# A change to a kernel

A Trainium2 kernel in raw Bass. Each change is traced through the code before it is run; then its result is given, and at the end why.

## The inputs

From the reference program:

~~~python
D_MODEL = 1024
BATCH = 1
SEQ = 512
DEPTH = 2
CTX_LEN = 256
GRID_W = 64
N_MIXERS = 2
N_HEADS = 8
HEAD_DIM = 64
V_DIM = 2 * HEAD_DIM
QK_WIDTH = N_HEADS * 2 * HEAD_DIM
V_WIDTH = N_HEADS * V_DIM
ROPE_THETA = 10000.0
ROPE_PAIRS = HEAD_DIM // 4
N_FOURIER_GROUPS = 4
FOURIER_GROUP = D_MODEL // N_FOURIER_GROUPS
D_FF = 2816
N_MOD = 9
Q_BLOCK = 128
EPS = 1e-6
N_ATTN_LAYERS = (DEPTH + N_MIXERS - 1) // N_MIXERS
N_FOURIER_LAYERS = DEPTH // N_MIXERS
DEPTH_2 = 1
NSA_HEADS = 8
NSA_KV_HEADS = 2
NSA_GROUP = NSA_HEADS // NSA_KV_HEADS
SWA_HEADS = 8
SWA_KV_HEADS = 2
SWA_GROUP = SWA_HEADS // SWA_KV_HEADS
NSA_WIDTH = NSA_HEADS * HEAD_DIM
SWA_WIDTH = SWA_HEADS * HEAD_DIM
NSA_KV_WIDTH = NSA_KV_HEADS * HEAD_DIM
SWA_KV_WIDTH = SWA_KV_HEADS * HEAD_DIM
CMP_LEN = 32
CMP_STRIDE = 16
CMP_HIDDEN = 256
SLC_LEN = 64
SLC_TOPK = 8
NSA_WINDOW = 256
SLC_QUERY_CHUNK = 64
SWA_WINDOW = 128
BAND_BLOCK = 128
N_GROUPS = 4
EXPERTS_PER_GROUP = 8
EXPERT_TOPK = 2
EXPERT_FF = 256
def setup_inputs(seed=0):
    out = dict(first_inputs(seed))
    for name, value in second_inputs(seed + 1).items():
        if name != "x":
            out[name + "_2"] = value
    return out
def setup_inputs(seed=0):
    import zlib
    import numpy as np
    out = dict(_drawn_inputs(seed))
    spreads = {}
    factors = {'attn_q_g': 4.855,
     'attn_k_g': 4.042,
     'attn_lam_q1': 3.201,
     'attn_lam_k1': 3.914,
     'attn_lam_q2': 3.43,
     'attn_lam_k2': 5.482,
     'norm_mix_g_2': 4.053,
     'cmp_pos_k_2': 6.729,
     'b_group_2': 27.456,
     'b_expert_2': 20.81,
     'norm_final_g_2': 8.048,
     'cmp_pos_v_2': 5.382,
     'sinks_2': 8.0,
     'norm_ffn_g_2': 5.878}
    for name, (base, spread) in spreads.items():
        noise = np.random.default_rng([zlib.crc32(name.encode()), seed]).standard_normal(out[name].shape)
        drawn = base * np.exp(spread * noise) if base else spread * noise
        out[name] = jnp.asarray(drawn.astype(out[name].dtype))
    for name, factor in factors.items():
        out[name] = (out[name] * factor).astype(out[name].dtype)
    return out
~~~

## The kernel

This version passes the check below. Parts that the changes do not touch are left out, as marked.

~~~python
from collections import namedtuple
from contextlib import ExitStack
import numpy as np
import concourse.bass as bass
from concourse import mybir
F32 = mybir.dt.float32
F32R = mybir.dt.float32r
ALU = mybir.AluOpType
ACT = mybir.ActivationFunctionType
AX_X = mybir.AxisListType.X
ds = bass.ds
P = 128
D = 1024
KD = D // P
NX = 512
NY = 256
NT = NX + NY
FF = 2816
KF = FF // P
NMOD = 9
EPS = 1e-6
CMP_LEN, CMP_STRIDE, CMP_HIDDEN = 32, 16, 256
# ... lines 23 to 32 left out
HD = 64
# ... lines 34 to 36 left out
SLOT = 2 * KD * P
FF_PARTS = ((6, 6, 6, 4), (12, 10))
class Count:
    def __init__(self, ctx, nc, name):
        self.sem = ctx.enter_context(nc.semaphore(name))
        self.at = 0
class Ring:
    def __init__(self, ctx, nc):
        self.buf = ctx.enter_context(nc.sbuf_tensor("weights", [P, SLOTS, SLOT], F32))
# ... lines 46 to 65 left out
def build(nc, io, ctx):
    def sb(name, shape, at=ctx, dtype=F32):
        return at.enter_context(nc.sbuf_tensor(name, shape, dtype))
    def count(name):
        return Count(ctx, nc, name)
    ring = Ring(ctx, nc)
    ring_at = nc.sbuf_base - SLOTS * SLOT * 4
    ps = ctx.enter_context(nc.psum_tensor("ps", [P, 8, 512], F32))
    xy = sb("xy", [P, KD, NT])
    xy_at = nc.sbuf_base - KD * NT * 4
    ones = sb("ones", [P, P])
    eps = sb("eps", [P, 1])
    mods = [sb(f"mods{i}", [P, NMOD * KD, 2 - i]) for i in range(2)]
# ... lines 79 to 109 left out
    area = (nc.sbuf_base + 63) // 64 * 64
    def placed(name, at, shape, dtype=F32):
# ... lines 112 to 129 left out
    def stage_buffers(tag, which=("big", "work"), own=None):
        nonlocal hbuf, h, big, work, rope, mod_w, cond_row
        own = ExitStack() if own is None else own
# ... lines 133 to 149 left out
    turn_done = [count(f"turned{s}") for s in range(1)]
# ... lines 151 to 153 left out
    mod_landed = [count(f"stage_weights_landed{b}") for b in range(2)]
# ... lines 155 to 193 left out
    fm = {n: count(("mixer_" if n[:3] == "wo_" else "first_") + n) for n in ("scaled", "in_high", "in_low", "w_high",
        "w_low", "product", "evacuated", "head_summed", "head_swapped", "rows_rooted", "rows_ready", "head_turned",
        "head_cos", "head_ready", "head_step", "tables_ready", "v_high", "v_low", "v_product",
        "v_evacuated", "lambda_exp", "scores", "top", "exp", "differences", "turned",
# ... lines 198 to 200 left out
    nm = {n: count("norm_" + n) for n in ("squared", "summed", "sums", "rooted", "spread", "early_high",
                                          "early_low")}
    def clear_squares(vector, cols):
        vector.memset(square_sum[:, 0:cols], 0.0).then_inc(nm["summed"].sem, 1)
    def square_tile(scalar, i, x, cols):
        scalar.wait_ge(nm["summed"].sem, i + (nm["summed"].at + 1))
        scalar.activation(last_square[:, 0:cols], x, ACT.Square).then_inc(nm["squared"].sem, 1)
    def add_square(vector, i, cols):
        vector.wait_ge(nm["squared"].sem, i + (nm["squared"].at + 1))
        vector.wait_ge(nm["summed"].sem, i + (nm["summed"].at + 1))
        vector.tensor_tensor(square_sum[:, 0:cols], square_sum[:, 0:cols], last_square[:, 0:cols], ALU.add)\
            .then_inc(nm["summed"].sem, 1)
    def squares_taken():
        nm["squared"].at += KD
        nm["summed"].at += KD
    def sum_squares(pe, cols, ahead=0):
        pe.wait_ge(nm["summed"].sem, nm["summed"].at + ahead)
        for j in range(cols // P):
            pe.matmul(token_sums[:, j:j + 1], square_sum[:, j * P:(j + 1) * P], ones[:, 0:1], start=(j == 0), stop=False)
        pe.wait_ge(nm["squared"].sem, nm["squared"].at + ahead)
        for j in range(cols // P):
            mm = pe.matmul(token_sums[:, j:j + 1], last_square[:, j * P:(j + 1) * P], ones[:, 0:1], start=False,
                           stop=(j == cols // P - 1))
        mm.then_inc(nm["sums"].sem, 1)
    def keep_busy(pe, n, bank=4):
        for _ in range(n):
            pe.matmul(ps[:, bank, 0:P], ident[:], ident[:], start=True, stop=True)
    def spread_roots(pe, cols):
        keep_busy(pe, 3)
        pe.wait_ge(nm["rooted"].sem, nm["rooted"].at + 2)
        for j in range(cols // P):
            mm = pe.matmul(ps[:, 6 + j // 4, j % 4 * P:(j % 4 + 1) * P], inverse[:, 1, j:j + 1].to_broadcast([P, P]), ident[:],
                           start=True, stop=True)
            if j in (3, cols // P - 1):
                mm.then_inc(nm["spread"].sem, 1)
    def token_roots(scalar, cols):
        scalar.wait_ge(nm["sums"].sem, nm["sums"].at + 1)
        scalar.activation(inverse[:, 0, 0:cols // P], token_sums[:, 0:cols // P], ACT.Sqrt, bias=eps[:, 0:1], scale=1.0 / D)\
            .then_inc(nm["rooted"].sem, 1)
    def invert_roots(vector, cols):
        vector.wait_ge(nm["rooted"].sem, nm["rooted"].at + 1)
        vector.reciprocal(inverse[:, 1, 0:cols // P], inverse[:, 0, 0:cols // P]).then_inc(nm["rooted"].sem, 1)
# ... lines 243 to 283 left out
    def load_mod(sync, i, b, tile, n):
        sync.dma_start(mod_w[b][:, 0:n], io["w_mod"][i, ds(tile, n)].rearrange("a p k -> p a k"))\
            .then_inc(mod_landed[b].sem, 16)
    def sum_mod(vector, i, b, tile, n, landed, sums, conds):
        vector.wait_ge(mod_landed[b].sem, landed)
# ... lines 289 to 299 left out
    def store_mod(vector, i, b, tile, n, sums, conds):
        vector.wait_ge(mod_summed.sem, sums)
        at = ds(tile, n)
        vector.tensor_tensor(mods[i][:, at, 0:conds], mod_sum[:, b, 0:n, 0:conds], bmod[:, at, 0:conds], ALU.add)\
# ... lines 304 to 306 left out
    def gains_of_mods(vector, i, norms, gates):
        for b in range(2):
            vector.wait_ge(mod_used[b].sem, mod_used[b].at)
        for j in norms:
            a = (3 * j + 1) * KD
            n = conds_of(i, 3 * j + 1)
            step(vector.scalar_tensor_tensor(mod_gain[i][:, j, :, 0:n], mods[i][:, a:a + KD, 0:n], 1.0,
                                             normg[:, j * KD:(j + 1) * KD, 0:n], ALU.add, ALU.mult))
        halve(vector, i, gates)
    def halve(vector, i, gates):
        for j in gates:
            g = mods[i][:, j * KD:(j + 1) * KD, 0:conds_of(i, j)]
            step(vector.tensor_scalar(g, g, 0.5, None, ALU.mult))
        steps_done(vector)
# ... lines 321 to 339 stand in the diff
                  3: ((0, 4), (0, 5), (1, 4)), 4: ((0, 6), (0, 7), (1, 5), (1, 6), (1, 7))}
        order = [i for c in range(1, 5) for i in groups[c]]
        done = {i: n + 1 for n, i in enumerate(order)}
        opened = {"pe": turn_done + proj_done + slab_done,
                  "vector": hidden_low + act_done + added + mod_used + [mod_summed],
                  "scalar": raw_done + exp_done + turn_ev}
        for counts in opened.values():
            for c in counts:
                c.at = 1
        z0, h0, j0 = scaled.at, in_high.at, in_low.at
        n0 = list(ring.n)
        x0 = nm["spread"].at
        def bank(c):
            return 5 if c == 0 else 3 + (c - 1) % 2
# ... lines 354 to 360 stand in the diff
        def sync_part(sync):
            sync.dma_start(cond, io["cond_columns"]).then_inc(loaded.sem, 16)
            for i in range(2):
                rows = slice(i * KD // 2, (i + 1) * KD // 2)
                sync.dma_start(xs[:, rows, :], io["xy"][:, rows, :]).then_inc(sm[f"x{i}"].sem, 16)
            mod_part(sync, 1)
            sync.dma_start(chosen, io["condition_rows"]).then_inc(tables.sem, 16)
            sync.dma_start(ident[:], io["ident"]).then_inc(tables.sem, 16)
            sync.dma_start(bmod[:], io["b_mod"][0]).then_inc(small_landed.sem, 16)
# ... lines 370 to 380 stand in the diff
            n = parts[c]
            pe.wait_ge(*part_landed(c))
            if c in (3, 4):
# ... lines 384 to 390 stand in the diff
            pe.wait_ge(sm["line"].sem, turn_of[c])
            for i in range(parts[c] // P):
# ... lines 393 to 404 stand in the diff
            pe.wait_ge(nm["summed"].sem, KD - 2)
            for j in range(NT // P):
                mm = pe.matmul(token_sums[:, j:j + 1], square_sum[:, j * P:(j + 1) * P], ones[:, 0:1], start=False,
                               stop=(j == NT // P - 1))
            mm.then_inc(nm["sums"].sem, 1)
            pe.wait_ge(silu_done.sem, 1)
            product(pe, 1)
            pe.wait_ge(tables.sem, 32)
            pe.wait_ge(nm["rooted"].sem, 2)
            for j in range(NT // P):
                mm = pe.matmul(ps[:, 6 + j // 4, j % 4 * P:(j % 4 + 1) * P], inverse[:, 1, j:j + 1].to_broadcast([P, P]),
                               ident[:], start=True, stop=True)
# ... lines 417 to 424 stand in the diff
            elif k == 3:
                turn(pe, 3)
                product(pe, 4)
            elif k == 4:
                turn(pe, 4)
                product(pe, 0)
            elif k == 5:
                turn(pe, 0)
        def before_second(pe):
            pe.wait_ge(sm["mods"].sem, 13)
        def scalar_part(scalar):
            def take_line(c):
                scalar.wait_ge(sm["product"].sem, turn_of[c])
                scalar.activation(line[c], ps[:, bank(c), 0:parts[c]], ACT.Copy).then_inc(sm["line"].sem, 1)
            def high(c, k):
                a, n = STREAMS[c]
                scalar.wait_ge(scaled.sem, z0 + done[c, k])
                scalar.activation(h_high[:, k, a:a + n], full[:, k, a:a + n], ACT.Identity,
                                  bias=shift[:, k, c:c + 1]).then_inc(in_high.sem, 1)
            for c in opened["scalar"]:
                scalar.sem_inc(c.sem, 1)
            scalar.wait_ge(loaded.sem, 16)
            scalar.activation(cond, cond, ACT.Silu).then_inc(silu_done.sem, 1)
            scalar.wait_ge(const_set.sem, 2)
            scalar.activation(warm[:, 0:1], eps[:], ACT.Sqrt)
            for k in range(KD):
                if k % (KD // 2) == 0:
                    scalar.wait_ge(sm[f"x{k // (KD // 2)}"].sem, 16)
                scalar.activation(squares[:, k, :], xs[:, k, :], ACT.Square).then_inc(nm["squared"].sem, 1)
# ... lines 454 to 481 left out
        def vector_part(vector):
            def take_mods(c):
                vector.wait_ge(sm["turned"].sem, turn_of[c])
                if c == 0:
                    last = MOD_BEFORE[0] - 1
                    vector.tensor_tensor(mods[0][:, last, :], ps[:, bank(0), 0:2], bmod[:, last, :], ALU.add)\
                        .then_inc(sm["mods"].sem, 1)
                    return
                both = ps[:, bank(c), 0:8].rearrange("p (k a c) -> p k a c", k=2, a=2)
                k = 2 * c - 2
                for a in range(2):
                    rows = slice(a * KD + k, a * KD + k + 2)
                    vector.tensor_tensor(mods[0][:, rows, :], both[:, :, a, :], bmod[:, rows, :], ALU.add)\
                        .then_inc(sm["mods"].sem, 1)
                vector.wait_ge(sm["mods"].sem, 3 * c - 1)
                vector.scalar_tensor_tensor(mod_gain[0][:, 0, k:k + 2, :], mods[0][:, KD + k:KD + k + 2, :], 1.0,
                                            normg[:, k:k + 2, :], ALU.add, ALU.mult).then_inc(sm["mods"].sem, 1)
                vector.wait_ge(sm["mods"].sem, 3 * c)
            def scale_in(c, k):
                a, n = STREAMS[c]
                vector.scalar_tensor_tensor(full[:, k, a:a + n], xs[:, k, a:a + n], gain[:, k, c:c + 1], spread_row(c),
                                            ALU.mult, ALU.mult).then_inc(scaled.sem, 1)
            def low(c, k):
# ... lines 505 to 507 left out
                vector.scalar_tensor_tensor(h_low[:, k, a:a + n], full[:, k, a:a + n], shift[:, k, c:c + 1],
                                            h_high[:, k, a:a + n].bitcast(F32), ALU.add, ALU.subtract).then_inc(in_low.sem, 1)
# ... lines 510 to 515 left out
            vector.memset(ones[:], 1.0).then_inc(const_set.sem, 1)
            vector.memset(eps[:], EPS).then_inc(const_set.sem, 1)
            for c in opened["vector"]:
                vector.sem_inc(c.sem, 1)
            for k in range(1, KD - 1):
                vector.wait_ge(nm["squared"].sem, k + 1)
# ... lines 522 to 526 left out
            vector.reciprocal(inverse[:, 1, 0:NT // P], inverse[:, 0, 0:NT // P]).then_inc(nm["rooted"].sem, 1)
            vector.wait_ge(small_landed.sem, 32)
            take_mods(1)
            vector.wait_ge(nm["spread"].sem, x0 + 2)
            for c in range(1, 5):
                if c > 1:
                    take_mods(c)
                if c < 4:
                    chain(groups[c])
            chain(groups[4][0:2])
            take_mods(0)
            chain(groups[4][2:])
        nm["squared"].at += KD
# ... lines 540 to 546 stand in the diff
        return Opening(order, sync_part, sums, before_step, before_second, scalar_part, vector_part)
    def split_ahead(eng, phases, split, item, before=None, early=False, pause=None):
        for j, ph in enumerate(phases):
            turns = ph[1]
            if before is not None:
                before(j)
            if pause is not None and j == len(phases) - 1:
                for t in range(turns):
                    split(ph, t, 1)
                    item(ph, t, 0)
                    pause(2 * t)
                    if t + 1 < turns:
# ... lines 559 to 578 left out
            item(ph, turns - 1, 1)
    STREAMS = ((0, NX), (NX, NY))
    def feed_forward(name, i, cols, gain, shift, gate, nxt, mod=None, opened=None, table=None):
        nonlocal mod_w, cond_row
        tag = f"_{name}_{i}"
        own = ExitStack()
        h_high, h_low = (sb(f"h_{p}{tag}", [P, KD, cols], own, F32R) for p in ("high", "low"))
        scratch = sb("scratch" + tag, [P, 7 * D], own)
        full = scratch[:, 0:KD * cols].rearrange("p (k n) -> p k n", k=KD)
        streams = STREAMS[:2 if cols > NX else 1]
        ns = len(streams)
        cuts = FF_PARTS[2 - ns]
# ... lines 591 to 601 stand in the diff
        phases = []
        n = first = 0
        for c, tiles in enumerate(cuts):
            phases.append(("gate_up", tiles // 2, n, first // 2, tiles, io[name + "_gu"], first, (0, SLOT)))
            n += tiles // 2
            phases.append(("down", dturns, n, c * dturns, tiles, io[name + "_d"], 0, (first * P, (first + tiles) * P)))
            n += dturns
            first += tiles
        slabs_of_slot = n
        n0 = list(ring.n)
        names = (high_done, slab_done, silu_g, act_done, hidden_high, hidden_low, added)
        b0, c0, s0, a0, e0, o0, r0 = ([c.at for c in cs] for cs in names)
        if mod is not None:
            conds, per = 2 - mod, sum(MOD_TURN[mod])
            at = [0, MOD_TURN[mod][0] * D, per * D, (per + conds) * D]
            mod_w = [scratch[:, at[b]:at[b + 1]].rearrange("p (a k) -> p a k", k=D) for b in range(2)]
            cond_row = scratch[:, at[2]:at[3]].rearrange("p (c k) -> p c k", k=D)
            first_tile = 0 if mod else MOD_BEFORE[0]
            w0 = [c.at for c in mod_used]
            l0 = [c.at for c in mod_landed]
# ... lines 622 to 631 left out
        def sum_mod_turn(vector, b, u, first_u, part=sum_mod):
# ... lines 633 to 635 left out
            if part is sum_mod:
                sum_mod(vector, mod, b, u * per + (first_tile + before), n, u * 16 + (l0[b] + 16), sums, c)
            elif part is store_mod:
                store_mod(vector, mod, b, u * per + (first_tile + before), n, sums, c)
            else:
                vector.wait_ge(mod_landed[b].sem, u * 16 + (l0[b] + 16))
# ... lines 642 to 646 left out
        with nc.Block() as block:
            @block.sync
            def _(sync):
# ... lines 650 to 654 left out
                if entry is not None:
                    entry.sync(sync)
                for j, ph in enumerate(phases):
                    kind, turns, n1, turn0 = ph[:4]
                    first = 0
                    if j == 0:
                        first = 1
                        load_slab(ph, 0, 0)
                        if table is not None:
                            sync.dma_start(table[0], table[1].rearrange("p k n -> p (k n)")).then_inc(tables.sem, 16)
                        if mod is not None:
                            sync.wait_ge(in_low.sem, j0 + KD * ns)
                            sync.dma_start(cond_row, io["cond"][:, 0:conds, :]).then_inc(small_landed.sem, 16)
# ... lines 668 to 673 left out
                        if mod is not None:
# ... lines 675 to 677 left out
                    elif mod is not None and (kind == "gate_up" or (mod and j == 1)):
# ... lines 679 to 682 left out
                    with sync.Fori(first, turns - 1) as t:
                        for s in range(2):
                            load_slab(ph, t, s)
                            if mod is not None and kind == "gate_up":
# ... lines 687 to 692 left out
                prefetch(sync, nxt, [n + slabs_of_slot for n in n0])
            @block.tensor
            def _(pe):
                def three(out, w_at, x_at, n, ready=None):
                    for k in range(n):
                        if ready is not None:
# ... lines 699 to 705 left out
                def slab(ph, t, s, first):
# ... lines 707 to 722 left out
                    if kind == "gate_up":
                        pe.wait_ge(act_done[s].sem, t * ns + (a0[s] + turn0 * ns))
                        if side_by_side:
                            for k in range(KD):
                                if entry is not None:
                                    entry.before_step(pe, k)
                                input_ready(k)
                                for j in range(2):
                                    w_at = slice((j * KD + k) * P, (j * KD + k + 1) * P)
                                    out = gate_up(s, j, 0)
                                    pe.matmul(out, w_high[:, s, w_at], h_high[:, k, 0:NX], start=(k == 0), stop=False)
                                    pe.matmul(out, w_high[:, s, w_at], h_low[:, k, 0:NX], start=False, stop=False)
                                    mm = pe.matmul(out, w_low[:, s, w_at], h_high[:, k, 0:NX], start=False,
                                                   stop=(k == KD - 1))
                        for j in range(2):
                            for c, (a, n) in enumerate(streams):
                                if side_by_side and c == 0:
                                    continue
                                mm = three(gate_up(s, j, c), lambda w, k: w[:, s, (j * KD + k) * P:(j * KD + k + 1) * P],
                                           lambda k: (h_high[:, k, a:a + n], h_low[:, k, a:a + n]), KD,
# ... lines 743 to 750 left out
                if entry is not None:
                    entry.sums(pe)
                else:
                    sum_squares(pe, cols)
                    spread_roots(pe, cols)
                    keep_busy(pe, 9)
                for ph in phases:
                    kind, turns, n1, turn0 = ph[:4]
                    for s in range(2):
# ... lines 760 to 763 left out
                        if entry is not None and s == 1 and n1 == 0:
                            entry.before_second(pe)
# ... lines 766 to 772 left out
            def _(scalar):
# ... lines 774 to 778 left out
                def item(ph, t, s):
                    kind, turn0 = ph[0], ph[3]
                    if kind == "gate_up":
# ... lines 782 to 787 left out
                        scalar.activation(a_high[:, ds(t * 2 + s, 1), :].rearrange("p a n -> p (a n)"),
                                          tmp[:, s, 0:cols], ACT.Copy).then_inc(hidden_high[s].sem, 1)
                    elif ph is phases[-1]:
# ... lines 791 to 793 left out
                        square_tile(scalar, t * 2 + s, xy[:, ds(t * 2 + s, 1), 0:cols].rearrange("p a n -> p (a n)"), cols)
                def before(j):
                    if j == 0 and mod is not None:
                        scalar.wait_ge(small_landed.sem, t0 + 48)
                        scalar.activation(cond_row, cond_row, ACT.Silu).then_inc(silu_done.sem, 1)
                if entry is not None:
                    entry.scalar(scalar)
                else:
                    for c in range(2):
                        early_high(scalar, w_high, 0, c, n0)
                    token_roots(scalar, cols)
                    for c in range(2, 4):
                        early_high(scalar, w_high, 0, c, n0)
                    for c, (a, n) in enumerate(streams):
                        for k in range(KD):
                            scalar.wait_ge(scaled.sem, z0 + c * KD + k + 1)
                            scalar.activation(h_high[:, k, a:a + n], full[:, k, a:a + n], ACT.Identity,
                                              bias=shift[:, k, c:c + 1]).then_inc(in_high.sem, 1)
# ... lines 812 to 818 left out
            def _(vector):
# ... lines 820 to 824 left out
                def item(ph, t, s):
                    kind, turn0 = ph[0], ph[3]
                    if kind == "gate_up":
# ... lines 828 to 833 left out
                        vector.tensor_tensor(a_low[:, at, :].rearrange("p a n -> p (a n)"), tmp[:, s, 0:cols],
                                             a_high[:, at, :].rearrange("p a n -> p (a n)").bitcast(F32), ALU.subtract)\
                            .then_inc(hidden_low[s].sem, 1)
                        if mod is not None and not (mod == 0 and s == 1 and ph is phases[-2] and isinstance(t, int) and t == ph[1] - 1):
                            sum_mod_turn(vector, s, t + mod_turn(ph), mod_turn(ph))
                    else:
# ... lines 840 to 845 left out
                        if ph is phases[-1] and not (isinstance(t, int) and t == dturns - 1 and s == 1):
                            add_square(vector, t * 2 + s, cols)
                def before(j):
                    if j == 0 and mod is not None:
# ... lines 850 to 857 left out
                    if j == len(phases) - 1:
                        clear_squares(vector, cols)
                def last_mods(n):
# ... lines 861 to 867 left out
                    for s in range(2):
                        mod_landed[s].at += 16 * mod_turns
# ... lines 870 to 872 left out
                if entry is not None:
                    entry.vector(vector)
                else:
                    invert_roots(vector, cols)
                    for c, (a, n) in enumerate(streams):
                        vector.wait_ge(nm["spread"].sem, x0 + c + 1)
                        for k in range(KD + 1):
                            if k < KD:
                                vector.scalar_tensor_tensor(full[:, k, a:a + n], xy[:, k, a:a + n], gain[:, k, c:c + 1],
                                                            spread_row(c), ALU.mult, ALU.mult).then_inc(scaled.sem, 1)
                            if k > 0:
# ... lines 884 to 886 left out
                                vector.scalar_tensor_tensor(h_low[:, k - 1, a:a + n], full[:, k - 1, a:a + n],
                                                            shift[:, k - 1, c:c + 1], h_high[:, k - 1, a:a + n].bitcast(F32),
                                                            ALU.add, ALU.subtract).then_inc(in_low.sem, 1)
                vector.wait_ge(in_low.sem, j0 + KD * ns)
                split_ahead(vector, phases, split, item, before, True, None if mod is None else last_mods)
                for s in range(2):
                    vector.wait_ge(added[s].sem, r0[s] + len(cuts) * dturns * ns)
        if entry is None:
            normed(ns)
        if table is not None:
# ... lines 897 to 899 left out
        if mod is not None:
# ... lines 901 to 904 left out
        for s in range(2):
# ... lines 906 to 908 left out
            added[s].at += len(cuts) * dturns * ns
# ... lines 910 to 919 left out
    def first_mixer(nxt):
        gain, shift, gate = mod_gain[0][:, 1], chunk(0, 3), chunk(0, 5)
# ... lines 922 to 927 left out
        Q = placed("Q", 32 * K1, [P, HEADS, NX])
        K = placed("K", 48 * K1, [P, HEADS, NT])
        h_high, h_low = placed("first_h_high", 72 * K1, [P, KD, NT], F32R), placed("first_h_low", 96 * K1, [P, KD, NT], F32R)
# ... lines 931 to 936 left out
        homes = {"R": ring_at + 2 * SLOT * 4, "A": area + 120 * K1, "B": area + 128 * K1,
                 "X": area + 48 * K1, "Y": area + 56 * K1, "Z": area + 64 * K1}
        split = {}
        for name, at in homes.items():
# ... lines 941 to 943 left out
        v_high = [nc.alloc_sbuf_tensor_at("value_w_high0", [P, KD, 2 * P], F32R, offset=homes["R"])[:],
                  nc.alloc_sbuf_tensor_at("value_w_high1", [P, KD, 2 * P], F32R, offset=homes["A"])[:]]
        v_low = [nc.alloc_sbuf_tensor_at("value_w_low0", [P, KD, NT], F32R, offset=xy_at)[:, :, NX:NT],
                 nc.alloc_sbuf_tensor_at("value_w_low1", [P, KD, 2 * P], F32R, offset=homes["B"])[:]]
# ... lines 948 to 953 left out
        wo_high = [placed("out_w_high0", 112 * K1, [P, SLOT], F32R), placed("out_w_high1", 48 * K1, [P, SLOT], F32R)]
        wo_low = [placed("out_w_low0", 132 * K1, [P, SLOT], F32R), placed("out_w_low1", 56 * K1, [P, SLOT], F32R)]
# ... lines 956 to 959 left out
        sums = slice(HD // 4 - 2, HD // 4)
# ... lines 961 to 964 left out
        def spread(pe, bank, n, hd, rows):
            for c in range(2):
                mm = pe.matmul(ps[c * HD:(c + 1) * HD, bank, 0:n], ident[0:HB, 2 * hd + c:2 * hd + c + 1].to_broadcast([HB, HD]),
                               rows, start=True, stop=True)
# ... lines 969 to 973 left out
            eng.wait_ge(fm["w_high"].sem, i + 1)
# ... lines 975 to 981 left out
        with nc.Block() as block:
# ... lines 983 to 996 left out
            def _(pe):
# ... lines 998 to 1004 left out
                def three(out, i, k, a, n, stop):
                    wh, wl = (w[:, k * P:(k + 1) * P] for w in split[home_of[i]])
                    pe.matmul(out, wh, h_high[:, k, a:a + n], start=(k == 0), stop=False)
                    pe.matmul(out, wh, h_low[:, k, a:a + n], start=False, stop=False)
                    return pe.matmul(out, wl, h_high[:, k, a:a + n], start=False, stop=stop)
# ... lines 1010 to 1019 left out
                def turn_head(i):
# ... lines 1021 to 1024 left out
                    T, rows = (Q, rows_q) if which == 0 else (K, rows_k)
                    mm = spread(pe, 7, NX, hd, rows[0:HB, 0:NX])
                    if which:
                        mm = spread(pe, 5, NY, hd, rows[0:HB, NX:NT])
# ... lines 1029 to 1031 left out
                for k in range(KD):
                    pe.wait_ge(fm["in_low"].sem, k + 1)
                    for i in range(3):
                        mm = three(ps[:, i, :], i, k, 0, NX, k == KD - 1)
                        if k == KD - 1:
                            mm.then_inc(fm["product"].sem, 1)
# ... lines 1038 to 1040 left out
                for i in range(3, HEADS):
# ... lines 1042 to 1046 left out
                    mm.then_inc(fm["product"].sem, 1)
# ... lines 1048 to 1050 left out
                for t in range(HEADS):
# ... lines 1052 to 1059 left out
                    mm.then_inc(fm["product"].sem, 1)
# ... lines 1061 to 1065 left out
                for z in range(UNITS):
# ... lines 1067 to 1074 left out
                    out, tok = ps[:, z % 4, 0:2 * P], slice(m * P, (m + 1) * P)
# ... lines 1076 to 1086 left out
            def _(scalar):
                def w_high(i):
                    s = i // 2 % 2
                    scalar.wait_ge(ring.landed[s], 16 * (n0[s] + i // 4 + 1))
                    if last_use(i) is not None:
                        scalar.wait_ge(fm["product"].sem, last_use(i) + 1)
                    scalar.activation(split[home_of[i]][0], ring.buf[:, s, i % 2 * T1:(i % 2 + 1) * T1], ACT.Copy)\
                        .then_inc(fm["w_high"].sem, 1)
                def evacuate(i):
                    scalar.wait_ge(fm["product"].sem, i + 1)
# ... lines 1097 to 1107 left out
                def v_split(v):
                    scalar.wait_ge(ring.landed[v % 2], 16 * (n0[v % 2] + 4 + v // 2 + 1))
                    if v < 2:
                        scalar.wait_ge(fm["product"].sem, 15 + v)
# ... lines 1112 to 1119 left out
                def in_high(k, c):
                    a, n = STREAMS[c]
                    scalar.wait_ge(fm["scaled"].sem, c * KD + k + 1)
                    scalar.activation(h_high[:, k, a:a + n], full[:, k, a:a + n], ACT.Identity,
                                      bias=shift[:, k, c:c + 1]).then_inc(fm["in_high"].sem, 1)
# ... lines 1125 to 1170 left out
            def _(gpsimd):
                for i in range(3):
                    w_low(gpsimd, i)
                for i in range(2 * HEADS):
                    hd, which = i % HEADS, i // HEADS
                    T = (Q, K)[which]
# ... lines 1177 to 1180 left out
            def _(vector):
# ... lines 1182 to 1212 left out
                def finish_head(i):
                    hd, which = i % HEADS, i // HEADS
                    T = (Q, K)[which]
# ... lines 1216 to 1282 left out
        with nc.Block() as block:
# ... lines 1284 to 1291 left out
            def _(pe):
                def scores(u):
# ... lines 1294 to 1296 left out
                    for a, n in STREAMS:
                        for c in range(2):
                            rows = slice(c * HD, (c + 1) * HD)
# ... lines 1300 to 1303 left out
                def turn(u):
# ... lines 1305 to 1309 left out
                    mm.then_inc(fm["turned"].sem, 1)
# ... lines 1311 to 1376 left out
            def _(scalar):
                def evacuate(u):
                    hd, q = u // QT, u % QT
                    scalar.wait_ge(fm["turned"].sem, u + 1)
# ... lines 1381 to 1424 left out
            def _(vector):
# ... lines 1426 to 1449 left out
                for u in range(tiles):
# ... lines 1451 to 1459 left out
                    if u >= 2:
                        vector.wait_ge(fm["turned"].sem, u - 1)
# ... lines 1462 to 1507 left out
    def fourier_mixer(nxt):
        gain, shift, gate = mod_gain[1][:, 1], chunk(1, 3), chunk(1, 5)
# ... lines 1510 to 1517 left out
        h_high, h_low = (placed(f"fourier_h_{p}", at * K1, [P, KD, NX], F32R) for p, at in (("high", 104), ("low", 120)))
        F_high, F_low = (placed(f"fourier_out_{p}", at * K1, [P, KD, NX], F32R) for p, at in (("high", 104), ("low", 120)))
        w_high = [nc.alloc_sbuf_tensor_at("fourier_w_high0", [P, SLOT], F32R, offset=ring_at + 2 * SLOT * 4)[:]] + \
# ... lines 1521 to 1527 left out
        product, high, low = proj_done[0], raw_done[0], raw_done[1]
        with nc.Block() as block:
# ... lines 1530 to 1538 left out
            def _(pe):
# ... lines 1540 to 1547 left out
                for u in range(units):
# ... lines 1549 to 1557 left out
                    mm.then_inc(product.sem, 1)
                pe.wait_ge(nm["early_low"].sem, l0 + 5)
                for m in range(KD):
                    g, half = m // 2, m % 2 * P
# ... lines 1562 to 1567 left out
                    mm.then_inc(product.sem, 1)
# ... lines 1569 to 1592 left out
            def _(scalar):
# ... lines 1594 to 1597 left out
                def evacuate(i):
                    scalar.wait_ge(product.sem, p0 + i + 1)
                    bank = ps[:, i % 6, :]
                    if i < units:
                        scalar.activation(Y_high[:, i // TT, i % TT, :], bank, ACT.Copy).then_inc(high.sem, 1)
                    else:
                        scalar.activation(F_high[:, i - units, :], bank, ACT.Copy).then_inc(high.sem, 1)
# ... lines 1605 to 1648 left out
            def _(vector):
# ... lines 1650 to 1657 left out
                def evacuate(i):
                    vector.wait_ge(high.sem, a0 + i + 1)
                    bank = ps[:, i % 6, :]
                    if i < units:
                        at = (slice(None), i // TT, i % TT, slice(None))
                        vector.tensor_tensor(Y_low[at], bank, Y_high[at].bitcast(F32), ALU.subtract).then_inc(low.sem, 1)
                    else:
                        k = i - units
                        vector.tensor_tensor(F_low[:, k, :], bank, F_high[:, k, :].bitcast(F32), ALU.subtract).then_inc(low.sem, 1)
# ... lines 1667 to 1706 left out
    def mixer_inputs(gain, F, G, full, split_h, split_w, V2, kcT, vc, nxt):
# ... lines 1708 to 1711 left out
        h_high, h_low = split_h
        w_high, w_low = split_w
# ... lines 1714 to 1732 left out
        with nc.Block() as block:
            @block.sync
            def _(sync):
# ... lines 1736 to 1744 left out
                def hidden_weights(v):
                    sync.wait_ge(proj_done[v].sem, p0[v] + 2 * turns)
                    for a in range(2):
                        sync.dma_start(w1[v][a], io["cmp_w1"][:, v, a * LP // 2:(a + 1) * LP // 2, :]).then_inc(mod_landed[v].sem, 16)
# ... lines 1749 to 1756 left out
            def _(pe):
# ... lines 1758 to 1788 left out
                def hidden(v):
                    pe.wait_ge(mod_landed[v].sem, m0[v] + 32)
# ... lines 1791 to 1836 left out
            def _(scalar):
# ... lines 1838 to 1853 left out
                for k in range(KD):
                    scalar.wait_ge(scaled.sem, z0 + k + 1)
                    scalar.activation(h_high[:, k, :], full[:, k, :], ACT.Copy).then_inc(in_high.sem, 1)
# ... lines 1857 to 1860 left out
                def value_rows(m, product):
                    scalar.wait_ge(proj_done[0].sem, n + product)
# ... lines 1863 to 1887 left out
            def _(vector):
# ... lines 1889 to 1907 left out
                for v in range(2):
                    for g in range(2):
                        for a in range(2):
                            half = slice(a * HD, (a + 1) * HD)
                            for e in range(2):
                                rows = F[half, 11 + 2 * v + g, e * CMP_STRIDE:e * CMP_STRIDE + NB * CMP_STRIDE]
                                rows = rows.rearrange("p (c l) -> p l c", l=CMP_STRIDE)[:, a::2, :]
# ... lines 1915 to 1986 left out
    def branches(block, F, V2, kcT, vc, Oab, O_high, O_low, w_high, w_low):
# ... lines 1988 to 1998 left out
        half = [slice(b * HD, (b + 1) * HD) for b in range(2)]
# ... lines 2000 to 2024 left out
        def _(pe):
# ... lines 2026 to 2036 left out
            def turn(c):
# ... lines 2038 to 2049 left out
                mm.then_inc(bm["turned"].sem, 1)
# ... lines 2051 to 2096 left out
        def _(vector):
# ... lines 2098 to 2130 left out
            def copy(cs):
                for c in cs:
                    if by_act[c]:
                        continue
                    vector.wait_ge(bm["turned"].sem, c + 1)
# ... lines 2136 to 2159 left out
        def _(scalar):
# ... lines 2161 to 2181 left out
            for u in range(UNITS):
                if u > 0:
                    output(u - 1)
                for c in of_unit[u][0:2]:
                    u_, blks = chunks[c]
                    w = CMP_BLOCKS if blks[0][0] == 0 else P
                    scalar.wait_ge(bm["turned"].sem, c + 1)
# ... lines 2189 to 2210 left out
    def merge_and_route(block, G, O_high, O_low, U_high, U_low, w_high, w_low):
        TT = NX // P
        NE, NG, PER = EXPERTS, GROUPS, EXPERTS // GROUPS
# ... lines 2214 to 2216 left out
        wr, rb, rev, base, slot_no, before, slot_table = (dst for dst, _, _ in router_tables())
# ... lines 2218 to 2223 left out
        shift = part(NE)
# ... lines 2225 to 2254 left out
        gain = gains2[:, 1]
        def turned(i):
            return ps[:, 2 * (i % 2):2 * (i % 2) + 2, :].rearrange("p b n -> p (b n)")
        if True:
# ... lines 2259 to 2282 left out
            def _(vector):
# ... lines 2284 to 2287 left out
                for m in range(KD):
                    vector.wait_ge(fm["wo_product"].sem, o0 + m + 1)
                    bank = 2 * (m % 4)
# ... lines 2291 to 2315 left out
                def rows(a, n):
# ... lines 2317 to 2398 left out
            def _(scalar):
# ... lines 2400 to 2405 left out
                for m in range(KD):
# ... lines 2407 to 2412 left out
                    scalar.activation(gained[:, m, :], xy[:, m, 0:NX], ACT.Copy, scale=gain[:, m, 0:1]).then_inc(scaled.sem, 1)
                token_roots(scalar, NX)
                scalar.wait_ge(nm["rooted"].sem, nm["rooted"].at + 2)
                for i in range(TT):
                    scalar.wait_ge(turn_done[0].sem, u0 + i + 1)
                    scalar.activation(hT[:, i, :], turned(i), ACT.Copy, scale=inverse[:, 1, i:i + 1]).then_inc(turn_ev[0].sem, 1)
                scalar.wait_ge(dve_chain.sem, mark[0])
                scalar.activation(gs[:, :, 8:8 + NG], gs[:, :, 8:8 + NG], ACT.Exp).then_inc(exp_done[0].sem, 1)
                for i in range(TT, 2 * TT):
                    scalar.wait_ge(turn_done[0].sem, u0 + i + 1)
                    scalar.activation(rows_of(i - TT), turned(i).rearrange("p (k n) -> p k n", k=KD), ACT.Copy).then_inc(turn_ev[0].sem, 1)
# ... lines 2424 to 2703 left out
    def combine():
# ... lines 2705 to 2707 left out
        gain = work[:, 0:D]
        sums = inverse[:, 0, 0:TT]
        t0, s0, a0, q0, r0 = tables.at, scaled.at, added[0].at, nm["squared"].at, nm["rooted"].at
        with nc.Block() as block:
            @block.sync
            def _(sync):
                sync.dma_start(gain, io["final_gain"]).then_inc(tables.sem, 16)
# ... lines 2715 to 2725 left out
            def _(scalar):
                scalar.activation(warm[:, 0:1], eps[:], ACT.Sqrt)
                for i in range(TT):
                    scalar.wait_ge(added[0].sem, a0 + i + 1)
                    if i >= 2:
                        scalar.wait_ge(nm["squared"].sem, q0 + i - 1)
                    scalar.activation(square[i % 2], Y[:, 0, i, :], ACT.Square, accum_out=sums[:, i:i + 1]).then_inc(nm["squared"].sem, 1)
                    scalar.wait_ge(nm["squared"].sem, q0 + i + 1)
# ... lines 2734 to 2761 left out
    feed_forward("ffn1", 0, NT, mod_gain[0][:, 0], chunk(0, 0), chunk(0, 2), two(io["w_qk"]), mod=0,
                 opened=first_gu("ffn1", 0))
# ... lines 2764 to 2769 left out
    F = big[:, 0:16 * NX].rearrange("p (k n) -> p k n", k=16)
# ... lines 2771 to 2786 left out
    w_high = [placed("merge_w_high0", 136 * 1024, [P, SLOT], F32R), over("merge_w_high1", hbuf_at + KD * NX * 4, [P, SLOT])]
# ... lines 2788 to 2801 left out
def layouts(a):
# ... lines 2803 to 2825 left out
    af, at = 2 * np.pi * (np.outer(f, f) % W) / W, 2 * np.pi * (np.outer(t, t) % NX) / NX
# ... lines 2827 to 2877 left out
    cols = np.concatenate([a["x"][0], a["ctx"][0]]).T
# ... lines 2879 to 2901 left out
    arrays, io = {}, {}
    for name, a in layouts({k: np.asarray(v) for k, v in inputs.items()}).items():
        arrays[f"in_{name}"] = np.ascontiguousarray(a)
        io[name] = nc.dram_tensor(f"in_{name}", a.shape, F32, kind="ExternalInput").ap()
    for name, rows in (("token_rows", NX), ("pair_rows", 2 * NX)):
        io[name] = nc.dram_tensor(name, (rows, D), F32, kind="Internal").ap()
# ... lines 2908 to 2911 left out
~~~

## The check

Each version is built for the chip and then run in the instruction-level simulator with its race detector on. The run must end, and the outputs must be finite and agree with the reference within bounds. A version can fail by a data race, a semaphore race, a deadlock, NaN or inf, wrong values, a read of memory that it has not written, or a refusal by the build. The simulator fills memory that was never written with NaN and refuses most reads of bytes that still belong to an earlier tile. The race detector takes semaphore waits and drains, with what follows from them, as order. Queue order serves between TensorE's matmuls and transposes, except in the row-tile case below; on another engine it does not order a compute instruction's write after an earlier compute instruction's read, whatever the distance. It also counts as data races, when nothing orders them, two engines on one PSUM bank and 32-partition quadrant, reads included; two matmuls from different row tiles of one tiling mode into one bank and quadrant; and two Pool instructions in which different Q7 cores both read or both write the same 16 partitions, the cores being counted from each operand's start partition. A wait on an engine's compute instruction covers its earlier compute instructions. Most reads of SBUF or PSUM bytes last written under another tensor's name are refused, padding included.

## Change 1, to the kernel above

~~~diff
--- before.py
+++ after.py
@@ -321,19 +321,23 @@
     MOD_TURN = ((3, 2), (3, 3))
     MOD_BEFORE = [NMOD * KD - KF // 2 * sum(n) for n in MOD_TURN]
     Opening = namedtuple("Opening", "order sync sums before_step before_second scalar vector")
-    def opening(nxt, scratch, homes, w_high, h_high, h_low, gain, shift):
+    def opening(nxt, scratch, homes, split_at, w_high, h_high, h_low, gain, shift):
         parts = [MOD_BEFORE[0] % 4 * P] + [4 * P] * (MOD_BEFORE[0] // 4)
         squares = scratch[:, 0:KD * NT].rearrange("p (k n) -> p k n", k=KD)
         full = squares
         def at(offset, name, shape):
             return nc.alloc_sbuf_tensor_at(name, shape, F32, offset=offset)[:]
         w = [scratch[:, KD * NT:KD * NT + KD * P].rearrange("p (k n) -> p k n", k=KD)]
-        w += [at(homes[(c - 1) % 2], f"first_mod{c}", [P, KD, 4 * P]) for c in range(1, 5)]
+        w += [at(homes[(0, 1, 1, 0)[c - 1]], f"first_mod{c}", [P, KD, 4 * P]) for c in range(1, 5)]
+        w[3] = None
+        third = [at(split_at + (2 * i + 1) * SLOT * 4, f"first_mod3_{i}", [P, KD // 2, 4 * P]) for i in range(2)]
+        def columns_of(c, k):
+            return third[k // (KD // 2)][:, k % (KD // 2), :] if c == 3 else w[c][:, k, :]
         line = [at(homes[0] + 16384, "first_mod_line0", [P, P])]
         line += [ring.buf[:, 2, (c - 1) * 4 * P:c * 4 * P] for c in range(1, 5)]
         cond = at(homes[1] + 16384, "cond_columns", [P, KD, 32])
         chosen = at(homes[1] + 16384 + 1024, "condition_rows", [P, 2])
-        sm = {n: count("start_" + n) for n in ("x0", "x1", "product", "line", "turned", "mods")}
+        sm = {n: count("start_" + n) for n in ("x0", "x1", "product", "line", "turned", "mods", "third")}
         xs = xy[:]
         turn_of = {1: 1, 2: 2, 3: 3, 4: 4, 0: 5}
         groups = {1: ((0, 0), (0, 1), (1, 0)), 2: ((0, 2), (0, 3), (1, 1), (1, 2), (1, 3)),
@@ -354,7 +358,8 @@
         def mod_part(sync, c):
             sync.dma_start(w[c], io["w_mod_first"][c, :, :, 0:parts[c]]).then_inc(mod_landed[1 if c == 0 else c % 2].sem, 16)
         def part_landed(c):
-            return (mod_landed[1].sem, 48) if c == 0 else (mod_landed[c % 2].sem, 16 * ((c + 1) // 2))
+            return {0: (mod_landed[1].sem, 32), 1: (mod_landed[1].sem, 16), 2: (mod_landed[0].sem, 16),
+                    3: (sm["third"].sem, 32), 4: (mod_landed[0].sem, 32)}[c]
         def first_slab(sync, s):
             src = nxt[s][1]
             sync.dma_start(ring.buf[:, s, 0:src.shape[1]], src).then_inc(ring.landed[s], 16)
@@ -370,11 +375,12 @@
             sync.dma_start(normg[:], io["norm_g"][0]).then_inc(small_landed.sem, 16)
             mod_part(sync, 2)
             first_slab(sync, 0)
+            for i in range(2):
+                rows = slice(i * KD // 2, (i + 1) * KD // 2)
+                sync.dma_start(third[i], io["w_mod_first"][3, :, rows, :]).then_inc(sm["third"].sem, 16)
             sync.wait_ge(sm["product"].sem, 1)
-            mod_part(sync, 3)
-            sync.wait_ge(sm["product"].sem, 2)
             mod_part(sync, 4)
-            sync.wait_ge(mod_landed[1].sem, 32)
+            sync.wait_ge(mod_landed[0].sem, 32)
             mod_part(sync, 0)
             first_slab(sync, 1)
         def product(pe, c):
@@ -384,7 +390,7 @@
                 pe.wait_ge(sm["mods"].sem, 3 * (c - 2))
             for half in range(2):
                 for j in range(4):
-                    mm = pe.matmul(ps[32 * j:32 * j + 32, bank(c), 0:n], cond[:, 2 * j + half, :], w[c][:, 2 * j + half, :],
+                    mm = pe.matmul(ps[32 * j:32 * j + 32, bank(c), 0:n], cond[:, 2 * j + half, :], columns_of(c, 2 * j + half),
                                    start=(half == 0), stop=(half == 1))
             mm.then_inc(sm["product"].sem, 1)
         def turn(pe, c):
@@ -393,12 +399,16 @@
                 mm = pe.matmul(ps[:, bank(c), 2 * i:2 * i + 2], line[c][:, i * P:(i + 1) * P], chosen,
                                start=True, stop=True)
             mm.then_inc(sm["turned"].sem, 1)
+        def held_busy(pe, n):
+            for _ in range(n):
+                pe.matmul(ps[:, 5, 0:P], ones[:], ones[:], start=True, stop=True)
         def sums(pe):
             for c in opened["pe"]:
                 pe.sem_inc(c.sem, 1)
             pe.wait_ge(const_set.sem, 1)
-            for _ in range(32):
-                pe.matmul(ps[:, 5, 0:P], ones[:], ones[:], start=True, stop=True)
+            held_busy(pe, 36)
+            pe.wait_ge(nm["squared"].sem, KD // 2)
+            held_busy(pe, 8)
             pe.wait_ge(nm["squared"].sem, KD)
             for j in range(NT // P):
                 pe.matmul(token_sums[:, j:j + 1], squares[:, KD - 1, j * P:(j + 1) * P], ones[:, 0:1], start=(j == 0), stop=False)
@@ -417,8 +427,11 @@
                 if j in (3, NT // P - 1):
                     mm.then_inc(nm["spread"].sem, 1)
             turn(pe, 1)
+            held_busy(pe, 4)
             product(pe, 2)
+            held_busy(pe, 4)
             turn(pe, 2)
+            held_busy(pe, 4)
         def before_step(pe, k):
             if k == 2:
                 product(pe, 3)
@@ -540,7 +553,7 @@
         nm["summed"].at += KD - 2
         normed(2)
         tables.at = 32
-        mod_landed[0].at, mod_landed[1].at = 32, 48
+        mod_landed[0].at, mod_landed[1].at = 32, 32
         silu_done.at = 1
         loaded.at = 16
         small_landed.at = 32
@@ -591,11 +604,12 @@
         a_high, a_low = (sb(f"hidden_{p}{tag}", [P, cuts[0], cols], own, F32R) for p in ("high", "low"))
         hidden_at = nc.sbuf_base - 2 * cuts[0] * cols * 4
         w_high, w_low = (sb(f"weights_{p}{tag}", [P, 2, SLOT], own, F32R) for p in ("high", "low"))
+        split_at = nc.sbuf_base - 4 * SLOT * 4
         dturns = KD // 2
         names = (scaled, in_high, in_low)
         z0, h0, j0 = (c.at for c in names)
         x0 = nm["spread"].at
-        entry = None if opened is None else opening(opened, scratch, (hidden_at, hidden_at + cuts[0] * cols * 4), w_high,
+        entry = None if opened is None else opening(opened, scratch, (hidden_at, hidden_at + cuts[0] * cols * 4), split_at, w_high,
                                                     h_high, h_low, gain, shift)
         order = [(c, k) for c in range(ns) for k in range(KD)] if entry is None else entry.order
         ready_at = {i: n + 1 for n, i in enumerate(order)}
~~~

### Trace

1. The hunks, in order.
 - Signature and buffers: `opening` takes `split_at`. `w[c]` homes become (0,1,1,0). `w[3]` becomes None, and part 3 lives in `third[0]` and `third[1]`, each [P,4,512], read through `columns_of`. A count `third` is added.
 - `part_landed`: part 0 waits `mod_landed[1]` at 32, part 1 `mod_landed[1]` at 16, part 2 `mod_landed[0]` at 16, part 3 `third` at 32, part 4 `mod_landed[0]` at 32.
 - `sync_part`: two `third` DMAs are added. `mod_part(sync, 3)` and the wait on product 2 go. Part 4 now follows product 1, and the gate before part 0 is `mod_landed[0]` at 32.
 - `product`: the moving operand is `columns_of(c, 2 * j + half)`.
 - `held_busy`: filler matmuls into bank 5 (36, 8, then 4 three times) and a wait on squared at KD // 2.
 - Final counts: `mod_landed[1].at` goes from 48 to 32.
 - `feed_forward`: computes and passes `split_at`.

2. Sizes. With NT = 768 columns, `cuts` is (6, 6, 6, 4), so a_high and a_low are 6·768·4 = 18432 bytes each. A home holds 8·512·4 = 16384 bytes, and `line[0]`, `cond` and `chosen` sit above 16384. SLOT is 2·8·128 = 2048, so one slot is 8192 bytes. w_high and w_low have two slots each, 32768 bytes in all, and `split_at` is the start of w_high. `third[0]` starts at +8192 (w_high slot 1) and `third[1]` at +24576 (w_low slot 1). Each is 4·512·4 = 8192 bytes, an exact fit. MOD_BEFORE[0] = 72 − 55 = 17, so `parts` is [128, 512, 512, 512, 512] and the DMA shapes [P, 4, 512] agree.

3. Can a weight split overwrite `third` before product 3 reads it? The other branch's printed early splits use slot 0; those of the opening are in lines 454 to 481, left out. The printed `split(ph, t, 1)` for slot 1 comes after `entry.scalar`. In it `take_line(3)` would do `scalar.wait_ge(sm["product"].sem, turn_of[c])` with value 3. Products run 1, 2, 3, 4, 0, so value 3 means product 3 has read both halves. The call itself is in left-out lines, but product 3's line must be taken for turn 3 to proceed. The vector's low split follows the scalar's high split. No failure shows in the printed lines.

4. Names and indices of `third`. For c = 3, k = 0 to 3 reads `third[0][:, 0..3]` and k = 4 to 7 reads `third[1][:, 0..3]`. The DMA rows are 0:4 and 4:8 of part 3. Both DMAs add 16 and the wait is for 32, the full total of both, so neither one's partial completions can satisfy it. The bytes are written under the name they are read by.

5. Home reuse. Part 4 goes to home 0, which held part 1. The sync queue does `sync.wait_ge(sm["product"].sem, 1)` first, and the increment is on the last matmul of product 1, after all its reads of `w[1]`. The data overwrite is ordered. Home 1 keeps part 2 alone.

6. `mod_landed[1]`. Part 1 brings it to 16. Part 0 is issued after sync's wait on product 1, and product 1 began with `pe.wait_ge(*part_landed(c))`, that is `mod_landed[1]` at 16. Part 1 has therefore landed fully before part 0 can add. Part 0's wait for 32 is sound, and the final count of 32 matches.

7. `mod_landed[0]`. Parts 2 and 4 both add 16 to it. `part_landed(2)` waits for 16 and `part_landed(4)` for 32. Can part 4 be in flight while part 2 is not yet landed? The sync order is: part 2, first slab 0, `third` twice, `sync.wait_ge(sm["product"].sem, 1)`, part 4. What does product 1 imply? On TensorE the waits before it are const_set, squared at 4, squared at 8, summed at 6, `silu_done` at 1 and `mod_landed[1]` at 16. Those stand for the x loads, the cond load and part 1. None concerns `mod_landed[0]`.

8. Does the issue order on the sync queue help? The Trainium skill on DMA says that completion is not FIFO per issuing engine, that a semaphore counts up to 16 engines finishing independently, and that with two DMAs in flight on one semaphore a wait for the first multiple of 16 can pass on the second's early increments. So `mod_landed[0]` at 16 can be reached, for example, with 10 increments from part 2 and 6 from part 4. Product 2 would then read rows of `w[2]` not yet landed.

9. Did the earlier text have the same overlap? It issued part 4 after `sync.wait_ge(sm["product"].sem, 2)`. Product 2 starts only after `mod_landed[0]` reaches 16, at which time only part 2 had been issued on it. Part 3 was on `mod_landed[1]`, after product 1. Those waits kept one DMA in flight per semaphore. The diff removes the product-2 wait and leaves part 4 on part 2's semaphore. The later `sync.wait_ge(mod_landed[0].sem, 32)` is after part 4 is issued and cannot separate them.

10. Could another printed wait close it? The vector's waits on `small_landed` and the scalar's on `x0`, `x1` and `loaded` concern other DMAs. The last event before part 4 is product 1's completion. On TensorE the wait on `mod_landed[0]` at 16 stands in product 2, after `turn(pe, 1)`, so it is later than product 1. The overlap stays open.

11. `held_busy` in bank 5. All writes are TensorE, full 128-row operands, with `ones` covered by the const_set wait at 1. Bank 5 is `bank(0)`, which product 0 writes from step 4 onward with its own start flag; its readers wait on product 5 or turn 5. The new fillers come before the first slab's steps, so no reader of part 0's result is present. The extra wait on squared at 4 is met by the scalar's fourth square, and does not depend on TensorE.

12. Deadlock. Part 4 needs product 1, which needs only part 1 and earlier loads. Part 0 and slab 1 need part 4 landed, which needs no later product. Product 3 needs `third`, issued without a gate. No cycle appears.

13. Weighing. Layout, values, bank use and progress hold in the printed lines. One fault remains: the wait for 16 on `mod_landed[0]` can be met by increments of part 2 or of part 4, since nothing orders part 2's landing before part 4's issue. A detector that takes order only from waits should report this as a semaphore race, before any value can be judged. An unordered read of `w[2]` is its consequence and ranks second.

Verdict before the run: it fails with a semaphore race (chance of passing: 6 in 100).

### Result

The version failed with a semaphore race.

~~~text
SemaphoreRace: PE (I-481) waits for semaphore $118 stage_weights_landed0 >= 16, which can be met by SP (I-69) (incremented it to 16) and also by SP (I-74) (incremented it to 32): on hardware the wait may pass after either.
~~~

## Trying a fix

Steps 7 to 9 found this. The tensor engine's wait (I-481) for 16 on `stage_weights_landed0`, which is `mod_landed[0]`, can be met by part 2's DMA, likely I-69, or part 4's, likely I-74. Part 4's issue needs part 2's landing first, so the sync queue waits for it there.

~~~diff
--- before.py
+++ after.py
@@ -380,4 +380,5 @@
                 sync.dma_start(third[i], io["w_mod_first"][3, :, rows, :]).then_inc(sm["third"].sem, 16)
             sync.wait_ge(sm["product"].sem, 1)
+            sync.wait_ge(mod_landed[0].sem, 16)
             mod_part(sync, 4)
             sync.wait_ge(mod_landed[0].sem, 32)
~~~

At the new wait only part 2 has been issued on `mod_landed[0]`, so 16 means its full landing, and part 4's increments follow those that product 2's wait counted. Part 4 still needs only product 1, and no count changes. Part 2 is issued without a gate, so no cycle arises. The remaining risk is a fault hidden behind this one, such as the reuse of slot 1 under `third`, whose splits rest partly on left-out lines. Chance of passing: 88 in 100.

The patched version passed the check.

It was not run on a chip. The try's words "Part 4 still needs only product 1" leave out the new wait: part 4 now needs part 2's landing as well. The patch cures the fault: part 4 is issued on `mod_landed[0]` after part 2 has landed in full. It gives up any overlap of these two transfers, and part 0 and slab 1 queue behind the same wait. Giving part 4 its own count would be another way to mend it; that would change its increment in `mod_part`, its entry in `part_landed`, the gate before part 0 and the final counts.

## Why change 1 failed

The rule that decides the case is in the Trainium skill's DMA page: up to 16 engines finish independently, so with two DMAs in flight on one semaphore a wait for the first multiple of 16 can pass before the first has landed. Before the change, sync's wait on product 2 protected these lines, since product 2 itself waits for part 2. A chip would be exposed too: product 2 could multiply stale bytes of `w[2]` (not run).

The trace in hindsight. The forecast was right. Steps 7 to 9 decided it, and they hold: product 1 implies nothing about part 2's landing. Step 3 rested on left-out lines for the slot 1 splits and for where `take_line(3)` is called; the patched version keeps `third` unchanged and passes, which settles that doubt for the check.

To carry over. When a change removes a wait between two DMAs that add to one semaphore, check every wait that counts the first DMA's increments and not the second's: the second's issue must still be ordered after that wait, or after the first DMA's full landing. Otherwise wait for the first before issuing the second, or give the second its own semaphore.
